# A change to a kernel

A Trainium2 kernel in raw Bass. Each change is traced through the code before it is run; then its result is given, and at the end why.

## The inputs

From the reference program:

~~~python
D_MODEL = 2048
BATCH = 1
SEQ = 256
DEPTH = 2
N_A_LAYERS = DEPTH // 2
N_B_LAYERS = DEPTH - N_A_LAYERS
SSM_WIDTH = D_MODEL // 2
SSM_GROUP = 16
SSM_GROUPS = SSM_WIDTH // SSM_GROUP
SSM_STATE = 64
DT_MIN = 0.001
DT_MAX = 0.1
N_HEADS = 16
HEAD_DIM = 128
N_KV_HEADS = 4
HEADS_PER_KV = N_HEADS // N_KV_HEADS
ATTN_WIDTH = N_HEADS * HEAD_DIM
KV_WIDTH = N_KV_HEADS * HEAD_DIM
N_BRANCH = 3
CMP_BLOCK = 32
CMP_STRIDE = 16
SEL_BLOCK = 64
N_SELECT = 16
WINDOW = 512
Q_BLOCK = 64
B_IN_WIDTH = ATTN_WIDTH * (1 + N_BRANCH) + N_BRANCH * N_HEADS
LN_EPS = 1e-5
DEEPNORM_ALPHA = (2 * DEPTH) ** 0.25
DEEPNORM_BETA = (8 * DEPTH) ** -0.25
MASK_VALUE = -1e30
FORCE_SCORE = 1e6
DEPTH_2 = 1
DIFF_WIDTH = D_MODEL // 2
SB_WIDTH = D_MODEL - DIFF_WIDTH
DIFF_QK_DIM = 64
DIFF_V_DIM = 2 * DIFF_QK_DIM
DIFF_HEADS = DIFF_WIDTH // DIFF_V_DIM
SB_HEAD_DIM = 128
SB_HEADS = SB_WIDTH // SB_HEAD_DIM
D_FF = 4 * D_MODEL
ROPE_THETA = 500000.0
ROPE_FRACTION_DEN = 4
BLOCK_Q = 128
def setup_inputs(seed=0):
    out = dict(first_inputs(seed))
    for name, value in second_inputs(seed + 1).items():
        if name != "x":
            out[name + "_2"] = value
    return out
def setup_inputs(seed=0):
    import zlib
    import numpy as np
    out = dict(_drawn_inputs(seed))
    spreads = {}
    factors = {'a_lam_re': 64.0,
     'a_b_re': 3.596,
     'a_b_im': 3.661,
     'a_c_re': 3.674,
     'a_c_im': 3.496,
     'a_b_glu': 38.178,
     'cmp_pos_k': 61.542,
     'cmp_pos_v': 8.0,
     'lambda_q1_2': 8.0,
     'lambda_k1_2': 8.0}
    for name, (base, spread) in spreads.items():
        noise = np.random.default_rng([zlib.crc32(name.encode()), seed]).standard_normal(out[name].shape)
        drawn = base * np.exp(spread * noise) if base else spread * noise
        out[name] = jnp.asarray(drawn.astype(out[name].dtype))
    for name, factor in factors.items():
        out[name] = (out[name] * factor).astype(out[name].dtype)
    return out
~~~

## The kernel

This version passes the check below. Parts that the changes do not touch are left out, as marked.

~~~python
import math
import numpy as np
import concourse.bass as bass
from concourse import mybir
F32 = mybir.dt.float32
F32R = mybir.dt.float32r
ALU = mybir.AluOpType
ACT = mybir.ActivationFunctionType
AX_X = mybir.AxisListType.X
P = 128
TOK = 256
NT = TOK // P
# ... lines 13 to 20 left out
NST = 32
PH, NB = 4, TOK // 4
QST = NST // 4
# ... lines 24 to 52 left out
ROTARY_AT = [(1, 6), (1, 7), (2, 1), (2, 3), (7, 3), (7, 7), (8, 3), (8, 5)]
# ... lines 54 to 62 left out
    def wait(self, value=None):
# ... lines 64 to 67 left out
_CONST = {}
# ... lines 69 to 75 left out
def constants():
    c = np.zeros((P, CONST_W), np.float32)
    def put(name, value):
        at, width = _CONST[name]
        c[:, at:at + width] = value.reshape(P, width)
# ... lines 81 to 103 left out
def build(nc, ins, out):
# ... lines 105 to 108 left out
    def at(name, shape, dt, offset):
        return nc.alloc_sbuf_tensor_at(name, shape, dt, offset=offset)
# ... lines 111 to 113 left out
    RAW = at("raw", [P, SLOTS, 2, COLS], F32, base)
    WHL = at("w_high_low", [P, 2, SPLIT, 2, COLS], F32R, base + 32 * K1)
    WH, WL = (WHL[:, part, :, :, :] for part in range(2))
    XX = at("x_high_low", [P, KT, 2, TOK], F32R, base + 64 * K1)
    XH, XL = (XX[:, :, part, :] for part in range(2))
    X = at("x_rows", [P, NT, DM], F32, base + 96 * K1)
    HH = at("h_high", [P, KT, TOK], F32R, base + 112 * K1)
    HL = at("h_low", [P, KT, TOK], F32R, base + 128 * K1)
    placed = {}
    def region(start, limit):
        place = [start]
        def take(name, shape, dt=F32):
            size = int(np.prod(shape[1:])) * 4
            t = at(name, shape, dt, base + place[0])
            placed[name] = base + place[0]
# ... lines 129 to 132 left out
    END = 207 * K1 + 500
# ... lines 134 to 143 left out
    STATS = at("ln_stats", [P, NT, 4, 6], F32, placed["param_rows"])
    CS = at("chunk_squares", [P, NT, 4], F32, placed["param_rows"] + 256)
    MV = small("mean_var", [P, NT, 2])
    LDT = at("log_dt_rows", [P, 2], F32, placed["mean_var"])
    RSTD = small("rstd", [P, 8])
    MHALF = small("minus_half", [P, 8])
    TINY = small("tiny", [P, 2])
    MS = small("mean_squares", [P, 8])
    HNC = small("head_gains", [P, 2])
    ssm = region(157 * K1, END)
    UT = ssm("u_cols", [P, CB, PH, NB])
    YT = ssm("y_cols", [P, CB, TOK])
    ZT = ssm("z_cols", [P, CB, TOK])
# ... lines 157 to 169 stand in the diff
    CXC = at("c_powers_compact", [P, 3, 2, QST, 16], F32, placed["z_cols"])
    BASE = at("rotation_base", [P, 2, NST, 16], F32, placed["transposed_tmp"])
    XF = [at("x_cols0", [P, KT // 2, TOK], F32, placed["u_cols"]), at("x_cols1", [P, KT // 2, TOK], F32, base + 112 * K1)]
    CX = [at(f"c_powers{i}", [P, PH, 2, QST, 2, 16], F32, base + (96 + 8 * i) * K1) for i in range(2)]
    GL = at("g_low", [P, CB, TOK], F32R, base + 96 * K1)
    core = region(112 * K1, 144 * K1)
    BT = core("b_rows", [P, QST, 2, P])
    BU = core("block_inputs", [P, 2, QST, NB])
    T1 = core("products_a", [P, 2, QST * NB])
    T2 = core("products_b", [P, 2, QST * NB])
    BB = core("b_powers", [P, 2, QST, PH, 2, 16])
    CC = core("c_compact", [P, 2, NST, 16])
# ... lines 182 to 191 left out
    KVC = at("kv_cmp", [P, 2, 2, CSTRIDE, TOK // CSTRIDE, 2, KVH], F32R, base + 112 * K1)
# ... lines 193 to 209 left out
    GT = at("gate_cols", [P, TOK], F32, placed["probs"])
    GW = at("gate_w", [P, KT, GATES], F32, base + kv_end)
    GWS = [at("gate_w_high", [P, KT, GATES], F32R, base + kv_end + 3 * K1),
           at("gate_w_low", [P, KT, GATES], F32R, base + kv_end + 6 * K1)]
    HN = at("normed_rows", [P, NT, DM], F32, base + 173 * K1)
    GB2 = at("gain_bias", [P, 2, DM], F32, base + 181 * K1)
    SQR = at("row_squares_out", [P, COLS], F32, base + 203 * K1)
# ... lines 217 to 226 left out
    SA, SB, SC = (at(f"stick_{x}", [P, 2, 384], F32, placed[y]) for x, y in zip("abc", ("probs_first", "probs_second", "mixed_cols")))
# ... lines 228 to 233 left out
    RD = at("root_diagonals", [P, NT, P], F32, placed["rotary_tmp"])
    LAM4 = at("lambda_rows", [P, 4, 64], F32, base + 206 * K1)
    LSM = at("lambda_small", [P, 8], F32, base + 207 * K1)
# ... lines 237 to 243 left out
    PAIRS = ACC + BANKS
# ... lines 245 to 247 left out
    slot_used = sem("slot_used")
    acc_free = sem("acc_free")
    act_part = sem("act_part")
# ... lines 251 to 267 left out
    zeroed = sem("zeroed")
    glu_bias = sem("glu_bias")
    ring_full, ring_read = sem("ring_full"), sem("ring_read")
    bb_ready, cx_first, cx_ready = sem("bb_ready"), sem("cx_first"), sem("cx_ready")
    bb_spread, cx_spread = sem("bb_spread"), sem("cx_spread")
    diag_ready, decay_ready = sem("diag_ready"), sem("decay_ready")
    inputs_read, scanned = sem("inputs_read"), sem("scanned")
# ... lines 275 to 315 left out
    def bu_fill(q, ri):
        return q_fill(q + 1) - 3 + ri
# ... lines 318 to 321 left out
    def _(sp):
# ... lines 323 to 341 left out
        for s in range(SLOTS):
            slot(U_AIN, s, rows_cols(A_IN, 2 * P * s, 0))
            if s in (1, 3, 4):
                x_piece(1 + (1, 3, 4).index(s))
# ... lines 346 to 391 left out
        for n in range(12):
            half, kind = divmod(n, 6)
# ... lines 394 to 407 left out
    def _(pe):
# ... lines 409 to 450 left out
        def tile_turn(first, n, rows=0):
            t, b = divmod(n, 4)
            if t:
                pe.wait_ge(tr_tmp, first + PORTIONS.index((0, 4 * b, 4)) + 1)
# ... lines 455 to 468 left out
        def transposes(first, rows, ready=None, i0=0, i1=8):
# ... lines 470 to 506 left out
        def c_turn(n):
# ... lines 508 to 512 left out
            for ri in range(2):
                for cb in range(4):
                    for w in range(2):
                        pick = ID.rearrange("p (s w c) -> p s w c", w=2, c=16)[:, :, w, :]
                        o = bank[64 * w:64 * w + 64, (4 * ri + cb) * 64:(4 * ri + cb + 1) * 64].rearrange("p (s c) -> p s c", c=16)
                        ins_ = nc.tensor.matmul(o, CN[:, ri, 4 * n + cb, :], pick, start=True, stop=True)
# ... lines 519 to 527 left out
        def u_turn():
            bank = ring(u_fill())
            pe.wait_ge(acc_free, 1)
            for st in range(QST):
                s4 = st % 4
                for k in range(PH):
                    ins_ = nc.tensor.matmul(bank[32 * k:32 * k + 32, st * NB:(st + 1) * NB], ID[:, 32 * s4:32 * s4 + 32],
                                            UT[:, st // 4, PH - 1 - k, :], start=True, stop=True)
            ins_.then_inc(ring_full, 1)
        def bu(q):
# ... lines 538 to 542 left out
            for ri in range(2):
                bank = ring(bu_fill(q, ri))
                for st in range(QST):
                    ins_ = nc.tensor.matmul(bank[:, st * NB:(st + 1) * NB], BT[:, st, ri, :], UP[q % 2][:, st, :],
                                            start=True, stop=True)
                ins_.then_inc(ring_full, 1)
        def taps(q):
            pe.wait_ge(cx_first, q + 1)
            pe.wait_ge(cx_spread, q + 1)
            bank = ring(tap_fill(q))
            for cb in range(2):
                for s4 in range(4):
                    st = 4 * cb + s4
                    for ri in range(2):
                        cols = BB[:, ri, st, 0, :, :].rearrange("p w c -> p (w c)")
                        o = bank[32 * s4:32 * s4 + 32, 96 * cb:96 * cb + 96].rearrange("p (d c) -> p d c", d=3)
# ... lines 559 to 564 stand in the diff
            y_ = BK[3].rearrange("p (b t) -> p b t", b=2)
            for cb in range(2):
                nc.tensor.matmul(y_[:, cb, :], DG[:, cb, :], UT[:, 2 * q + cb, :, :].rearrange("p i n -> p (i n)"),
                                 start=cb == 0, stop=False, skip_group_check=True)
            pe.wait_ge(ring_read, tap_fill(q) + 1)
            for cb in range(2):
                for d in range(3):
                    ins_ = nc.tensor.matmul(y_[:, cb, d * NB:3 * NB], KD[:, cb, d, :],
                                            UT[:, 2 * q + cb, 0:3 - d, :].rearrange("p i n -> p (i n)"),
                                            start=False, stop=False, skip_group_check=True)
            ins_.then_inc(taps_done, 1)
        def y(q):
            pe.wait_ge(hs_ready, q + 1)
            y_ = BK[3].rearrange("p (b t) -> p b t", b=2)
            for cb in range(2):
                for i in range(PH):
                    for ri in range(2):
                        for s4 in range(4):
                            st = 4 * cb + s4
                            late = i < PH - 1
                            ins_ = nc.tensor.matmul(y_[32 * s4:32 * s4 + 32, cb, i * NB + late:(i + 1) * NB],
                                                    CX[q % 2][:, i + 1 if late else 0, ri, st, :, :].rearrange("p w c -> p (w c)"),
                                                    H[:, ri, st, 0:NB - late], start=False, stop=ri == 1, skip_group_check=True)
            ins_.then_inc(y_full, 1)
        def beside(tau):
            if tau == 0:
                x_turn(1)
                params_turn(1)
            if tau == 2:
                x_turn(2)
            if tau == 3:
                x_turn(3)
            if tau == 7:
                c_turn(0)
                c_turn(1)
            if tau == 9:
                b_turn(0)
                u_turn()
            if tau == 10:
# ... lines 604 to 609 stand in the diff
                bu(1)
            if tau == 17:
                y(0)
            if tau == 18:
                taps(1)
            if tau == 21:
                b_turn(2)
            if tau == 22:
                bu(2)
            if tau == 23:
                y(1)
            if tau == 24:
                taps(2)
            if tau == 27:
                b_turn(3)
            if tau == 28:
                bu(3)
            if tau == 29:
# ... lines 628 to 633 stand in the diff
            beside(s)
        pe.wait_ge(split_done, TR_X + 8)
        for au in range(1, 4):
            gemm(U_AIN + au, G_AIN + au, "cols", extras=lambda s, au=au: beside(SLOTS * au + s))
        for n, (c, k) in enumerate(GLU_ORDER):
            if k == 0:
                pe.wait_ge(acc_free, G_GLU + c - 1)
            pe.wait_ge(h_ready, k + 1)
            tick(SLOTS * U_GLU + n, n, "cols", (G_GLU + c) % 2, 2 * k, k == 0, k == 3, HH, GL)
            if n == 2:
                y(3)
        for c in range(3):
# ... lines 646 to 661 left out
        for kv_ in range(2):
            for s4 in range(4):
                s = 4 * kv_ + s4
                pe.wait_ge(lo_ready, (U_KV + 3) * SLOTS + s + 1)
                for i8 in range(8):
                    i = 8 * s4 + i8
                    half, i16 = divmod(i, CSTRIDE)
# ... lines 669 to 798 left out
        def diff_scores(n):
            h = n % 4
            if h == 0:
                pe.wait_ge(acc_free, G_QKV + 6 * (n // 4) + 3)
                pe.wait_ge(rot_done, 4 * (n // 4) + 4)
                pe.wait_ge(zeroed, 7)
# ... lines 805 to 881 left out
        for n in range(12):
            j, kind = divmod(n, 6)
# ... lines 884 to 918 left out
        def wide(unit, free, pairs, ready=None, extras=None):
            for s in range(SLOTS):
# ... lines 921 to 924 left out
                for m in range(4):
                    if s == 0 and m % 2 == 0:
                        pe.wait_ge(acc_free, free[m // 2])
                    both = PAIRS[pairs[m // 2]][:, m % 2, :]
                    for j in range(2):
                        nc.tensor.matmul(both, WH[:, k, j, m * P:(m + 1) * P], XX[:, 2 * s + j, :, :].rearrange("p c t -> p (c t)"),
                                         start=s == 0 and j == 0, stop=False, skip_group_check=True)
                    for j in range(2):
                        ins_ = nc.tensor.matmul(both[:, 0:TOK], WL[:, k, j, m * P:(m + 1) * P], XH[:, 2 * s + j, :],
# ... lines 934 to 956 left out
    def _(act):
# ... lines 958 to 1007 left out
        def c_copy(n):
            bank = filled(C_FILL + n)
            for ri in range(2):
                ins_ = nc.scalar.activation(CC[:, ri, 16 * n:16 * n + 16, :].rearrange("p s c -> p (s c)"),
                                            bank[:, 256 * ri:256 * ri + 256], ACT.Copy, scale=-1.0 if ri else 1.0)
            ins_.then_inc(ring_read, 1)
        def c_spread(q):
            act.wait_ge(ring_read, C_FILL + q // 2 + 1)
            if q < 2:
                act.wait_ge(zeroed, 5)
# ... lines 1018 to 1023 left out
        def b_spread(q):
# ... lines 1025 to 1027 left out
            else:
                act.wait_ge(zeroed, 1)
# ... lines 1030 to 1034 left out
        def c_powers_spread(q):
            act.wait_ge(cx_ready, q + 1)
            for w in range(2):
                h = slice(64 * w, 64 * w + 64)
                ins_ = nc.scalar.activation(CX[q % 2][h, 1:4, :, :, w, :].rearrange("p k r s c -> p (k r s) c"),
                                            CXC[h, :, :, :, :].rearrange("p k r s c -> p (k r s) c"), ACT.Copy)
            ins_.then_inc(cx_spread, 1)
# ... lines 1042 to 1050 left out
        def bu_copy(q):
            if q:
                act.wait_ge(inputs_read, q)
            for ri in range(2):
                bank = filled(bu_fill(q, ri))
                nc.scalar.activation(BU[:, ri, :, :].rearrange("p s n -> p (s n)"), bank[:, :], ACT.Copy).then_inc(ring_read, 1)
        def taps_copy(q):
            bank = filled(tap_fill(q))
            if q:
                act.wait_ge(taps_done, q)
            else:
                act.wait_ge(zeroed, 2)
            for s4 in range(4):
                h = slice(32 * s4, 32 * s4 + 32)
                dst = KD.rearrange("p b d c -> p (b d) c")[h, :, 32 * s4:32 * s4 + 32]
                ins_ = nc.scalar.activation(dst, bank[h, 0:192].rearrange("p (a c) -> p a c", c=32), ACT.Copy)
            ins_.then_inc(ring_read, 1)
        def diagonals(q):
            if q:
                act.wait_ge(taps_done, q)
            for cb in range(2):
# ... lines 1072 to 1080 stand in the diff
            if au == 0:
                act.wait_ge(split_done, TR_X + 8)
            for b in range(2):
                ins_ = nc.scalar.activation(UT[:, 4 * au + 2 * b:4 * au + 2 * b + 2, :, :].rearrange("p m i n -> p (m i n)"),
                                            ACC[au][:, b, :], ACT.Copy)
            ins_.then_inc(acc_free, 1)
        def z_epilogue(zu):
            for b in range(2):
                if b == 0:
                    done(SLOTS * (zu + 3))
                nc.scalar.activation(ZT[:, 4 * zu + 2 * b:4 * zu + 2 * b + 2, :].rearrange("p m t -> p (m t)"),
                                     ACC[zu][:, b, :], ACT.Tanh, scale=0.5).then_inc(act_part, 1)
# ... lines 1093 to 1095 left out
        def beside(tau):
            if tau == 0:
                params_copy(1, 1)
                act.wait_ge(params_done, 1)
                nc.scalar.activation(SP[:, 0, :], PT[:, 1, 64:96], ACT.Exp).then_inc(tab_act, 1)
# ... lines 1101 to 1103 left out
            if tau == 1:
                act.wait_ge(tab_dve, 1)
                nc.scalar.activation(SP[:, 1, :], SP[:, 3, :], ACT.Exp)
                nc.scalar.activation(SP[:, 6, :], SP[:, 3, :], ACT.Exp, scale=float(PH)).then_inc(tab_act, 1)
            if tau == 2:
                act.wait_ge(tab_dve, 2)
                nc.scalar.activation(SP[:, 4:6, :], SP[:, 4:6, :], ACT.Sin, scale=SINK).then_inc(tab_act, 1)
                rounded(2, 4)
                x_cols(4, 6)
            if tau == 3:
                x_cols(6, 8)
                rounded(4, 6)
            if tau == 4:
                rounded(6, 8)
            if tau == 6:
                act.wait_ge(params_done, 2)
                diagonals(0)
# ... lines 1121 to 1127 stand in the diff
            if tau == 7:
                c_copy(0)
                c_copy(1)
                c_spread(0)
                c_spread(1)
            if tau == 8:
                u_copy(0)
                b_spread(0)
            if tau == 9:
                b_copy(0)
                u_turned()
            if tau == 10:
                c_powers_spread(0)
                bu_copy(0)
            if tau == 11:
                taps_copy(0)
                diagonals(1)
            if tau == 13:
                b_spread(1)
            if tau == 15:
                b_copy(1)
# ... lines 1149 to 1159 stand in the diff
            if tau == 19:
                b_spread(2)
            if tau == 21:
# ... lines 1163 to 1173 stand in the diff
            if tau == 25:
                b_spread(3)
            if tau == 27:
# ... lines 1177 to 1188 stand in the diff
                high(0)
            beside(tau)
        z_epilogue(1)
        assert seen[0] == 4 * SLOTS + LEAD, seen[0]
        high(0, 2)
        gelu(3)
        high(0, 3)
        for c in range(2):
            if c:
                high(0, 2)
            done(SLOTS * U_GLU + (6, 8)[c])
            for m in range(4):
# ... lines 1201 to 1228 left out
        def kvc_high(n):
            for k in range(4):
                b, half = divmod(k, 2)
# ... lines 1232 to 1238 left out
        unit(first=lambda: kvc_high(0))
        unit(first=lambda: kvc_high(1))
        unit(first=lambda: half_copy(U_KV + 2, G_KV + 2, flat(KS[:, 0:2, :])))
# ... lines 1242 to 1252 left out
        unit(first=comp_rows, extras=comp_hidden)
        unit(first=lambda: half_copy(U_KV + 4, G_KV + 3, VS[:, 0, :]))
        unit(first=lambda: half_copy(U_KV + 5, G_KV + 4, flat(KW[:, 0:2, :])))
        unit(first=lambda: half_copy(U_KV + 6, G_KV + 5, VW[:, 0, :]))
# ... lines 1257 to 1326 left out
        def row_square(i):
            t, c = divmod(i, 4)
# ... lines 1329 to 1344 left out
        def qkv_epilogue(n):
            j, kind = divmod(n, 6)
# ... lines 1347 to 1408 left out
        for n in range(12):
            j, kind = divmod(n, 6)
# ... lines 1411 to 1487 left out
    def _(v):
        steps = Steps(v, dve_steps)
        seen = [SLOTS]
        V = nc.vector
        def low(base_, n=1):
            for _ in range(n):
# ... lines 1494 to 1497 left out
                V.tensor_tensor(WL[:, k, :, :], RAW[:, p % SLOTS, :, :], WH[:, k, :, :].bitcast(F32), ALU.subtract).then_inc(
# ... lines 1499 to 1517 left out
        def split(high, low_, src, sem_=None):
# ... lines 1519 to 1521 left out
            V.tensor_tensor(low_, src, f32(high), ALU.subtract).then_inc(sem_ or split_done, 1)
        def rounding_left(i0, i1):
            for i in range(i0, i1):
                v.wait_ge(xh_ready, i + 1)
                V.tensor_tensor(XL[:, 2 * i:2 * i + 2, :], XF[i // 4][:, 2 * i % 8:2 * i % 8 + 2, :],
                                f32(XH[:, 2 * i:2 * i + 2, :]), ALU.subtract).then_inc(split_done, 1)
        def split_turned(first, i0=0, i1=8):
# ... lines 1529 to 1532 left out
        V.tensor_copy(PR[64:96, 1, :].rearrange("s (w p) -> s w p", w=2), LDT[64:96, :].unsqueeze(2).to_broadcast([32, 2, 64])).then_inc(rows_set, 1)
        TT = lambda o, a, b, op: steps.link(V.tensor_tensor(o, a, b, op))
        TS = lambda o, a, s1, s2, o1, o2: steps.link(V.tensor_scalar(o, a, s1, s2, o1, o2))
        dt, mag, theta, red, w2_ = (SP[:, i, :] for i in (0, 1, 2, 8, 9))
        lr, li = PT[:, 1, 0:32], PT[:, 1, 32:64]
        r_, rh, rl = SP[:, 10, :], SP[:, 12, :], SP[:, 14, :]
        cr, ci, inv, t0, t1, less = (SP[:, i, :] for i in (8, 9, 11, 13, 15, 7))
        def angles():
            v.wait_ge(tab_act, 1)
            V.tensor_tensor(SP[:, 3, :], lr, dt, ALU.mult).then_inc(tab_dve, 1)
            TT(theta, li, dt, ALU.mult)
# ... lines 1544 to 1551 left out
            TT(rl, r_, rh, ALU.subtract)
        def turns(whole, high, low_, sin_, cos_):
            TS(sin_, whole, MAGIC, -MAGIC, ALU.add, ALU.add)
            TT(sin_, high, sin_, ALU.subtract)
            TT(sin_, sin_, low_, ALU.add)
            TS(cos_, whole, 0.25, MAGIC, ALU.add, ALU.add)
            TS(cos_, cos_, -MAGIC, -0.25, ALU.add, ALU.add)
            TT(cos_, high, cos_, ALU.subtract)
            TT(cos_, cos_, low_, ALU.add)
            TS(cos_, cos_, 0.5, -0.5, ALU.min, ALU.max)
            V.tensor_scalar(sin_, sin_, 0.5, -0.5, ALU.min, ALU.max).then_inc(tab_dve, 1)
        def base_products():
            wide = [P, NST, 16]
            for o, f in ((BASE[:, 0, :, :], r_), (T1[:, 0, :].rearrange("p (s a) -> p s a", a=16), rh),
                         (T1[:, 1, :].rearrange("p (s a) -> p s a", a=16), rl)):
                TT(o, f.unsqueeze(2).to_broadcast(wide), const("steps").unsqueeze(1).to_broadcast(wide), ALU.mult)
        def base_turns():
            turns(BASE[:, 0, :, :], T1[:, 0, :].rearrange("p (s a) -> p s a", a=16), T1[:, 1, :].rearrange("p (s a) -> p s a", a=16),
                  BASE[:, 1, :, :], BASE[:, 0, :, :])
        def factors():
            TT(t0, lr, lr, ALU.mult)
            TT(t1, li, li, ALU.mult)
            TT(t0, t0, t1, ALU.add)
            steps.link(V.reciprocal(inv, t0))
            v.wait_ge(tab_act, 3)
            TT(AK[:, 1, 0, :], SP[:, 5, :], mag, ALU.mult)
            TT(AK[:, 1, 1, :], SP[:, 4, :], mag, ALU.mult)
            ar, ai = AK[:, 1, 0, :], AK[:, 1, 1, :]
            TS(less, ar, -1.0, None, ALU.add, ALU.bypass)
            TT(t0, less, lr, ALU.mult)
            TT(t1, ai, li, ALU.mult)
            TT(t0, t0, t1, ALU.add)
            TT(COEF[:, 0, 0, :], t0, inv, ALU.mult)
            TT(t0, ai, lr, ALU.mult)
            TT(t1, less, li, ALU.mult)
            TT(t0, t0, t1, ALU.subtract)
            TT(COEF[:, 0, 1, :], t0, inv, ALU.mult)
        def complex_times(out, a, b, n):
            wide = [P, n, 2, NST]
            steps.inc(V.tensor_tensor(PW[:, 0, 0:n, :, :], a, b[:, 0, :].unsqueeze(1).unsqueeze(1).to_broadcast(wide), ALU.mult))
            TT(PW[:, 1, 0:n, :, :], a, b[:, 1, :].unsqueeze(1).unsqueeze(1).to_broadcast(wide), ALU.mult)
            steps.inc(V.tensor_tensor(out[:, :, 0, :], PW[:, 0, 0:n, 0, :], PW[:, 1, 0:n, 1, :], ALU.subtract))
            TT(out[:, :, 1, :], PW[:, 0, 0:n, 1, :], PW[:, 1, 0:n, 0, :], ALU.add)
# ... lines 1595 to 1598 left out
        def b_powers(q, ri):
            st = slice(8 * q, 8 * q + 8)
            wide = [P, PH, QST, 16]
            if ri == 0:
# ... lines 1603 to 1606 left out
            f = [COEF[:, :, i, st].unsqueeze(3).to_broadcast(wide) for i in range(2)]
            b = [BN[:, i, st, :].unsqueeze(1).to_broadcast(wide) for i in range(2)]
            m = [T2[:, i, :].rearrange("p (k s c) -> p k s c", k=PH, c=16) for i in range(2)]
            steps.inc(V.tensor_tensor(m[0], f[0], b[ri], ALU.mult))
            TT(m[1], f[1], b[1 - ri], ALU.mult)
            ins_ = V.tensor_tensor(BBC[:, ri, :, :, :].rearrange("p s k c -> p k s c"), m[0], m[1], ALU.add if ri else ALU.subtract)
            if ri:
# ... lines 1614 to 1617 left out
        def c_powers(q, ri):
            st = slice(8 * q, 8 * q + 8)
            wide = [P, 3, QST, 16]
            if ri == 0:
                v.wait_ge(ring_read, C_FILL + q // 2 + 1)
                if q:
                    v.wait_ge(cx_spread, q)
            a = [AK[:, 1:4, i, st].unsqueeze(3).to_broadcast(wide) for i in range(2)]
            c = [CC[:, i, st, :].unsqueeze(1).to_broadcast(wide) for i in range(2)]
            m = [T2[:, i, 0:384].rearrange("p (k s c) -> p k s c", k=3, c=16) for i in range(2)]
            steps.inc(V.tensor_tensor(m[0], a[0], c[ri], ALU.mult))
            TT(m[1], a[1], c[1 - ri], ALU.mult)
            ins_ = V.tensor_tensor(CXC[:, :, ri, :, :], m[0], m[1], ALU.subtract if ri else ALU.add)
            if ri:
                ins_.then_inc(cx_ready, 1)
                v.wait_ge(cx_ready, q + 1)
            else:
                steps.link(ins_)
        def rotations(q, i):
            wide = [P, QST, 8, 8]
            st = slice(8 * q, 8 * q + 8)
            if q == 0 and i == 0:
                v.wait_ge(tab_act, 4)
            coarse = [BASE[:, j, st, 8:16].unsqueeze(3).to_broadcast(wide) for j in range(2)]
            fine = [BASE[:, j, st, 0:8].unsqueeze(2).to_broadcast(wide) for j in range(2)]
# ... lines 1643 to 1655 stand in the diff
            if i == 1:
                V.tensor_tensor(T2[:, :, :], sin_, wide2(BU)[:, ::-1, :], ALU.mult).then_inc(inputs_read, 1)
            if i == 2:
                steps.wait()
                v.wait_ge(inputs_read, q + 1)
                steps.inc(V.tensor_tensor(T1[:, 0, :], T1[:, 0, :], T2[:, 0, :], ALU.add))
                steps.link(V.tensor_tensor(T1[:, 1, :], T1[:, 1, :], T2[:, 1, :], ALU.subtract))
# ... lines 1663 to 1675 stand in the diff
                steps.inc(V.tensor_tensor(T1[:, :, :], cos_, T2[:, :, :], ALU.mult))
            if i == 1:
                if q:
                    v.wait_ge(y_full, q)
                steps.inc(V.tensor_tensor(wide2(H), sin_, T2[:, ::-1, :], ALU.mult))
            if i == 2:
                steps.wait()
                steps.inc(V.tensor_tensor(wide2(H)[:, 0, :], T1[:, 0, :], wide2(H)[:, 0, :], ALU.subtract))
                V.tensor_tensor(wide2(H)[:, 1, :], T1[:, 1, :], wide2(H)[:, 1, :], ALU.add).then_inc(hs_ready, 1)
                v.wait_ge(hs_ready, q + 1)
        def inputs(q):
            for i in range(3):
# ... lines 1688 to 1691 left out
        def states_end(q):
            turn_states(q, 1)
            turn_states(q, 2)
        def z_epilogue(zu):
            for b in range(2):
                part()
                zt = flat(ZT[:, 4 * zu + 2 * b:4 * zu + 2 * b + 2, :])
                ins_ = V.scalar_tensor_tensor(zt, zt, 1.0, ACC[zu][:, b, :], ALU.add, ALU.mult)
                if b:
                    ins_.then_inc(acc_free, 1)
                else:
                    steps.inc(ins_)
        def y_split(q):
            v.wait_ge(gelu_done, q + 1)
            if q < 3:
                v.wait_ge(y_full, 3)
            split(HH[:, 2 * q:2 * q + 2, :], GL[:, 2 * q:2 * q + 2, :], YT[:, 2 * q:2 * q + 2, :], h_ready)
        def beside(tau):
            if tau == 0:
                angles()
            if tau == 1:
                turns(r_, rh, rl, SP[:, 4, :], SP[:, 5, :])
# ... lines 1714 to 1721 left out
                factors()
                rounding_left(4, 8)
            if tau == 5:
                powers()
            if tau == 6:
                b_powers(0, 0)
            if tau == 7:
                b_powers(0, 1)
            if tau == 8:
                c_powers(0, 0)
                c_powers(0, 1)
            if tau == 9:
# ... lines 1734 to 1761 stand in the diff
            if tau == 13:
                v.wait_ge(params_done, 2)
                V.tensor_scalar(PT[:, 0, 72:80], PT[:, 0, 72:80], 0.5, None, ALU.mult, ALU.bypass).then_inc(glu_bias, 1)
                v.wait_ge(const_rest, 16)
                steps.inc(V.tensor_copy(ID_R[:, :], const("ident")))
        for tau in range(4 * SLOTS):
            if tau + LEAD >= seen[0]:
                low(0)
# ... lines 1770 to 1776 stand in the diff
        y_split(3)
        low(0, 3)
        for k in range(0, 8, 2):
            g_, z_ = flat(YT[:, k:k + 2, :]), flat(ZT[:, k:k + 2, :])
            steps.inc(V.scalar_tensor_tensor(g_, g_, 0.25, z_, ALU.mult, ALU.mult))
        steps.wait()
        for c in range(2):
            for b in range(2):
                part()
                part()
                g_ = flat(YT[:, 4 * c + 2 * b:4 * c + 2 * b + 2, :])
                ins_ = V.scalar_tensor_tensor(g_, ACC[c][:, b, :], 1.0, g_, ALU.add, ALU.mult)
# ... lines 1789 to 1830 left out
        def tile_normed(t, c):
            xr = X[:, t, c * COLS:(c + 1) * COLS]
            V.tensor_scalar(xr, xr, MV[:, t, 0:1], RSTD[:, t:t + 1], ALU.subtract, ALU.mult).then_inc(tile_rows, 1)
# ... lines 1834 to 1877 left out
        def kvc_add(n):
            pos = (PT[:, 0, 80:112], PT[:, 1, 96:128])[n]
            v.wait_ge(slot_used, SLOTS * (U_KV + n + 1))
            for k in range(4):
                b, half = divmod(k, 2)
                shift = pos[:, CSTRIDE * half:CSTRIDE * (half + 1)].unsqueeze(1).unsqueeze(1).to_broadcast([P, 2, TOK // CSTRIDE, CSTRIDE])
                V.tensor_tensor(kv_pieces(KVS[:, 4 * n + k, :]), kv_pieces(ACC[(G_KV + n) % 2][:, b, :]), shift,
                                ALU.add).then_inc(kv_added if k < 3 else acc_free, 1)
        def kvc_low(n, k):
            b, half = divmod(k, 2)
# ... lines 1888 to 1893 left out
            ins_ = V.tensor_tensor(lo_, kv_pieces(KVS[:, 4 * n + k, :]), f32(hi_), ALU.subtract)
# ... lines 1895 to 1901 left out
        unit(first=lambda: kvc_add(0), extras=kvc_lows(0))
        unit(first=lambda: kvc_add(1), extras=kvc_lows(1))
        unit(first=lambda: half_copy(U_KV + 2, G_KV + 2, flat(KS[:, 2:4, :])))
        unit()
        unit(first=lambda: half_copy(U_KV + 4, G_KV + 3, VS[:, 1, :]))
# ... lines 1907 to 1912 left out
        unit(first=lambda: half_copy(U_KV + 5, G_KV + 4, flat(KW[:, 2:4, :])))
# ... lines 1914 to 1916 left out
        V.tensor_tensor(GWS[1][:, :, :], GW[:, :, :], f32(GWS[0][:, :, :]), ALU.subtract).then_inc(gate_split, 1)
        unit(first=lambda: half_copy(U_KV + 6, G_KV + 5, VW[:, 1, :]))
# ... lines 1919 to 1936 left out
        def group(g, more, base_):
            def maxima(n):
                v.wait_ge(s_full, g * 10 + (n + 1))
                if n < 2:
                    c = CP[:, n, :, :]
                    bias = const("cmp_bias")[:, 16 * n:16 * n + 16].unsqueeze(1).to_broadcast([P, 4, 16])
                    steps.link(V.tensor_tensor(c, BK[n][:, 0:64].rearrange("p (h n) -> p h n", h=4), bias, ALU.add))
                    steps.link(V.tensor_reduce(NM[:, n, 0:4], c, AX_X, ALU.max))
                    V.tensor_tensor(c, c, NM[:, n, 0:4].unsqueeze(2).to_broadcast([P, 4, 16]), ALU.subtract).then_inc(nm_ready, 1)
# ... lines 1946 to 1977 left out
            def z_epilogue(j):
                v.wait_ge(o_read, g * 10 + (2, 6, 10)[j])
                for t in range(NT):
                    v.wait_ge(z_tanh, g * 6 + (2 * j + t + 1))
                    z_ = ZB[:, t, :]
                    ins_ = V.scalar_tensor_tensor(z_, z_, 1.0, ACC[(1 + j) % 2][:, t, :], ALU.add, ALU.mult)
                    if t:
                        ins_.then_inc(acc_free, 1)
                        v.wait_ge(acc_free, g * 4 + (G_NSA + 2 + j))
                    else:
                        steps.link(ins_)
                if j == 0:
                    V.tensor_tensor(YB[:, :, :], ZB[:, :, :], OB[:, 0, :, :], ALU.mult).then_inc(z_used, 1)
                    return
                steps.link(V.tensor_tensor(ZB[:, :, :], ZB[:, :, :], OB[:, j, :, :], ALU.mult))
                v.wait_ge(z_used, g * 3 + j)
                ins_ = V.tensor_tensor(YB[:, :, :], YB[:, :, :], ZB[:, :, :], ALU.add)
                ins_.then_inc(z_used, 1)
                if j == 2:
                    v.wait_ge(z_used, g * 3 + 3)
                    V.tensor_copy(TINY[:, 0:1], TINY[:, 1:2]).then_inc(rows_ready, 1)
            for j in range(3 + more):
                def beside(s, j=j):
# ... lines 2001 to 2007 left out
                    if i == 12:
                        z_epilogue(0)
                unit(base_, first=(lambda j=j: z_epilogue(j - 1)) if j > 1 else None, extras=beside)
            if more:
                q_epilogue(g, g + (parts[0] + 1))
            else:
                z_epilogue(2)
# ... lines 2015 to 2041 left out
        def natural(i):
            t, c = divmod(i, 4)
# ... lines 2044 to 2073 left out
        def lambdas():
            v.wait_ge(lam_act, 1)
            steps.link(V.tensor_tensor(LSM[:, 2:3], LSM[:, 1:2], LSM[:, 0:1], ALU.subtract))
# ... lines 2077 to 2079 left out
        def rotary(n, b):
            d = (DQ, KR)[n % 2][:, 2 * b:2 * b + 2, :]
            wide = [P, 2, TOK]
            v.wait_ge(rot_raw, 2 * n + b + 1)
            steps.link(V.stream_shuffle(flat(RT[:, :, :]), flat(d), PARTNER))
            steps.inc(V.tensor_tensor(RT[:, :, :], RT[:, :, :], const("sin").unsqueeze(1).to_broadcast(wide), ALU.mult))
            steps.link(V.tensor_tensor(d, d, const("cos").unsqueeze(1).to_broadcast(wide), ALU.mult))
            if n % 2:
                for m in range(2):
                    half = slice(64 * m, 64 * m + 64)
                    ins_ = V.tensor_tensor(DK[half, m, 2 * b:2 * b + 2, :], d[half, :, :], RT[half, :, :], ALU.add)
                    if m == 0:
                        steps.inc(ins_)
            else:
                ins_ = V.tensor_tensor(d, d, RT[:, :, :], ALU.add)
            ins_.then_inc(rot_done, 1)
            v.wait_ge(rot_done, 2 * n + b + 1)
# ... lines 2097 to 2099 left out
        def qkv_epilogue(n):
            j, kind = divmod(n, 6)
# ... lines 2102 to 2109 left out
            for b in range(2):
                dst = (SQ if kind == 3 else SK)[:, 2 * b:2 * b + 2, :]
                ins_ = V.scalar_tensor_tensor(dst, ACC[(G_QKV + n) % 2][:, b, :].rearrange("p (m t) -> p m t", m=2),
                                              HD ** -0.5 if kind == 3 else 1.0, RR[:, :].unsqueeze(1).to_broadcast([P, 2, TOK]),
# ... lines 2114 to 2136 left out
        def second_stage(kind, j, i):
            for h in range(4):
# ... lines 2139 to 2170 left out
                else:
                    if j and i == 4 * h + 8:
                        mean_square(order)
                    if i == 4 * h:
# ... lines 2175 to 2178 left out
                        V.scalar_tensor_tensor(a, b, 2.0, s_, ALU.mult, ALU.subtract).then_inc(sb_abs, 1)
                        if j and h >= 2:
                            normed(order - 2)
                    if i == 4 * h + 1:
                        a, b, c = SA[:, r, :], SB[:, r, :], SC[:, r, :]
                        v.wait_ge(sb_act, 3 * n + 2)
                        steps.link(V.tensor_tensor(b, b, a, ALU.subtract))
                        steps.link(V.tensor_tensor(c, b, BK[0][:, 0:384], ALU.subtract))
                        V.tensor_tensor(diagonal(c), diagonal(c), const("strict").unsqueeze(1).to_broadcast([P, 2, P]),
# ... lines 2188 to 2198 left out
        for n in range(12):
            j, kind = divmod(n, 6)
            def beside(s, n=n, j=j, kind=kind):
                if n < 2 and NATURAL[8 * n + s] is not None:
                    natural(NATURAL[8 * n + s])
                if n == 1:
                    if s == 3:
                        root()
                    if s == 4:
                        root_diagonals()
                    if s == 5:
                        rotary_tables()
                if n == 2 and s == 0:
                    lambda_sums()
                if n == 2 and s == 4:
# ... lines 2214 to 2225 stand in the diff
            if n == 0:
                qkv_epilogue(11)
            for i in (2 * n, 2 * n + 1):
                second_stage("sb", 1, i)
        def gained_left(chunk):
            for i in (2 * chunk, 2 * chunk + 1):
                v.wait_ge(tr_tmp, TR_H2 + i + 1)
                for j in range(2):
                    kt = 2 * i + j
                    ins_ = V.scalar_tensor_tensor(XL[:, kt, :], BK[i % 4][:, j * TOK:(j + 1) * TOK], PT[:, 0, 48 + kt:49 + kt],
                                                  f32(XH[:, kt, :]), ALU.mult, ALU.subtract)
                ins_.then_inc(split_done, 1)
# ... lines 2238 to 2258 left out
        def hidden(q, j):
            for b in range(2):
                v.wait_ge(hid_part, q * 8 + (2 * j + b + 1))
                both = PAIRS[b if j % 2 == 0 else 2 + b].rearrange("p m (c t) -> p m c t", c=2)
                sum_ = SUM[:, b, :].rearrange("p (m t) -> p m t", m=2)
                ins_ = V.tensor_tensor(sum_, sum_, both[:, :, 0, :], ALU.add)
# ... lines 2265 to 2277 left out
            for b in range(2):
                kt = 4 * j + 2 * b
                v.wait_ge(hid_high, q * 8 + (2 * j + b + 1))
                V.tensor_tensor(flat(HL[:, kt:kt + 2, :]), HID[:, b, :], f32(flat(HH[:, kt:kt + 2, :])), ALU.subtract).then_inc(h_ready, 1)
# ... lines 2282 to 2330 left out
    def _(pool):
        GP = nc.gpsimd
        steps = Steps(pool, pool_steps)
        GP.memset(PR[:, 0, :], 0.0).then_inc(pool_steps, 1)
        pool.wait_ge(pool_steps, 1)
        tiles = lambda w: w.rearrange("(k p) -> k p", p=P)
        rows = [(PR[0:16, 0, :], tiles(ins["ln_g"][0])), (PR[16:32, 0, :], tiles(ins["ln_b"][0])),
                (PR[32:48, 0, :], tiles(ins["ln1_2"][0])), (PR[48:64, 0, :], tiles(ins["ln2_2"][0])),
                (PR[64:72, 0, :], tiles(ins["a_d"][0])), (PR[72:80, 0, :], tiles(ins["a_b_glu"][0])),
                (PR[80:112, 0, :], ins["cmp_pos_k"])]
        assert len(rows) == PARAM_DMAS
        for dst, src in rows:
            pool.dma_start(dst, src).then_inc(params_in, 16)
        for i, name in enumerate(("diff_head_norm_2", "sb_head_norm_2")):
# ... lines 2345 to 2351 stand in the diff
        def rsqrt(n, t0=0, t1=NT):
            pool.wait_ge(ms_rows, n)
            GP.tensor_tensor(RSTD[:, t0:t1], MS[:, t0:t1], MHALF[:, t0:t1], ALU.pow).then_inc(rstd_rows, 1)
        def gains(dst, name, layer, cols):
            src = ins[name][layer] if layer is not None else ins[name]
            return dst, src[cols].partition_broadcast(P)
        pool.wait_ge(h_ready, 8)
        pool.wait_ge(y_full, 4)
        for i, name in enumerate(("cmp_w2_k", "cmp_w2_v")):
            pool.dma_start(W2[:, i, :], ins[name]).then_inc(kvp_in, 16)
        for half in range(2):
# ... lines 2363 to 2374 left out
            for n in range(4):
# ... lines 2376 to 2378 left out
                steps.link(GP.tensor_tensor(xr, xr, GB[:, 0, part_], ALU.mult))
                pool.wait_ge(slot_used, U_KV * SLOTS + 5 + 16 * half + 4 * n)
                ins_ = GP.tensor_tensor(xr, xr, GB[:, 1, part_], ALU.add)
# ... lines 2382 to 2393 left out
        for m in range(2):
            GP.memset(DK[64 - 64 * m:128 - 64 * m, m, :, :], 0.0).then_inc(zeroed, 1)
            pool.wait_ge(zeroed, 6 + m)
# ... lines 2397 to 2401 left out
        def head_rsqrt(order):
            pool.wait_ge(ms_dve, order + 1)
            r = order % 2
            GP.tensor_tensor(SM[:, r, 20:22], SM[:, r, 18:20], MHALF[:, 0:2], ALU.pow).then_inc(r_pool, 1)
        def second_stage(kind, j, i):
            for h in range(4):
# ... lines 2408 to 2412 left out
                else:
                    if j and i == 4 * h + 8:
                        head_rsqrt(order)
                    if i == 4 * h + 5:
                        pool.wait_ge(sb_act, 3 * n + 3)
                        d = SA[:, n % 2, :].rearrange("p (b q) -> p b q", b=3)[:, 0:3:2, :]
                        GP.tensor_tensor(d, d, const("strict").unsqueeze(1).to_broadcast([P, 2, P]), ALU.mult).then_inc(f_pool, 1)
# ... lines 2420 to 2449 left out
~~~

## The check

Each version is built for the chip and then run in the instruction-level simulator with its race detector on. The run must end, and the outputs must be finite and agree with the reference within bounds. A version can fail by a data race, a semaphore race, a deadlock, NaN or inf, wrong values, a read of memory that it has not written, or a refusal by the build. The simulator fills memory that was never written with NaN and refuses most reads of bytes that still belong to an earlier tile.

## Change 1, to the kernel above

~~~diff
--- before.py
+++ after.py
@@ -157,13 +157,16 @@
     BN = ssm("b_natural", [P, 2, NST, 16])
     RO = ssm("rotations", [P, 2, QST, NB])
     H = ssm("states", [P, 2, QST, NB])
-    DECAY = ssm("decay", [P, 2, QST, NB])
+    DECAY = ssm("decay", [P, QST, NB])
+    RO_SIN = ssm("rotations_sin1", [P, QST, NB])
     KD = ssm("tap_blocks", [P, 2, 3, P])
     DG = ssm("skip_diagonals", [P, 2, P])
     SP = ssm("ssm_params", [P, 16, NST])
     AK = ssm("a_powers", [P, 4, 2, NST])
     COEF = ssm("b_factors", [P, 4, 2, NST])
-    PW = ssm("power_tmp", [P, 2, 3, 2, NST])
+    RO_COS = ssm("rotations_cos1", [P, QST, NB])
+    PW = at("power_tmp", [P, 2, 3, 2, NST], F32, placed["rotations_cos1"])
+    ROT = [(RO[:, 0, :, :], RO[:, 1, :, :]), (RO_COS[:, :, :], RO_SIN[:, :, :])]
     CN = at("c_natural", [P, 2, CB, 64], F32, placed["y_cols"])
     UP = [at(f"u_phases{i}", [P, QST, NB], F32, placed["y_cols"] + (4 + 2 * i) * K1) for i in range(2)]
     BBC = at("b_powers_compact", [P, 2, QST, PH, 16], F32, placed["z_cols"] + 4 * K1)
@@ -559,6 +562,7 @@
                         ins_ = nc.tensor.matmul(o, cols, CX[q % 2][:, 0:3, ri, st, :, :].rearrange("p d w c -> p d (w c)"),
                                                 start=ri == 0, stop=ri == 1)
             ins_.then_inc(ring_full, 1)
+        def inside(q):
             pe.wait_ge(diag_ready, q + 1)
             if q:
                 pe.wait_ge(gelu_done, q)
@@ -604,6 +608,8 @@
                 bu(0)
             if tau == 11:
                 taps(0)
+            if tau in (12, 19, 25):
+                inside((12, 19, 25).index(tau))
             if tau == 15:
                 b_turn(1)
             if tau == 16:
@@ -628,6 +634,7 @@
                 y(2)
             if tau == 30:
                 taps(3)
+                inside(3)
         params_turn(0)
         for s in range(SLOTS):
             whole_tick(s)
@@ -1072,9 +1079,9 @@
                 ins_ = nc.scalar.activation(DG[:, cb, :], ID, ACT.Copy, scale=PT[:, 0, 64 + 2 * q + cb:65 + 2 * q + cb])
             ins_.then_inc(diag_ready, 1)
         def decay(q):
-            if q >= 2:
-                act.wait_ge(scanned, q - 1)
-            nc.scalar.activation(DECAY[:, q % 2, :, 1:NB], SP[:, 6, 8 * q:8 * q + 8].unsqueeze(2).to_broadcast([P, QST, NB - 1]),
+            if q:
+                act.wait_ge(scanned, q)
+            nc.scalar.activation(DECAY[:, :, 1:NB], SP[:, 6, 8 * q:8 * q + 8].unsqueeze(2).to_broadcast([P, QST, NB - 1]),
                                  ACT.Copy).then_inc(decay_ready, 1)
         def u_copy(au):
             done(SLOTS * (au + 1))
@@ -1121,7 +1128,6 @@
                 act.wait_ge(zeroed, 3)
                 act.wait_ge(tab_act, 2)
                 decay(0)
-                decay(1)
             if tau == 5:
                 act.wait_ge(tab_dve, 3)
                 nc.scalar.activation(BASE[:, :, :, :], BASE[:, :, :, :], ACT.Sin, scale=SINK).then_inc(tab_act, 1)
@@ -1149,11 +1155,11 @@
             if tau == 16:
                 u_copy(1)
                 bu_copy(1)
+                c_powers_spread(1)
             if tau == 17:
-                c_powers_spread(1)
                 gelu(0)
                 c_spread(2)
-                decay(2)
+                decay(1)
             if tau == 18:
                 taps_copy(1)
                 diagonals(2)
@@ -1163,11 +1169,11 @@
                 b_copy(2)
             if tau == 22:
                 bu_copy(2)
+                c_powers_spread(2)
             if tau == 23:
-                c_powers_spread(2)
                 gelu(1)
                 c_spread(3)
-                decay(3)
+                decay(2)
             if tau == 24:
                 taps_copy(2)
                 diagonals(3)
@@ -1177,12 +1183,13 @@
                 b_copy(3)
             if tau == 28:
                 bu_copy(3)
+                decay(3)
+                c_powers_spread(3)
+                z_epilogue(0)
             if tau == 29:
-                c_powers_spread(3)
                 gelu(2)
             if tau == 30:
                 taps_copy(3)
-                z_epilogue(0)
         for tau in range(4 * SLOTS):
             p = tau + LEAD
             if p >= seen[0]:
@@ -1643,13 +1650,13 @@
             m = [T2[:, j, :].rearrange("p (s a b) -> p s a b", a=8, b=8) for j in range(2)]
             steps.inc(V.tensor_tensor(m[0], coarse[0], fine[i], ALU.mult))
             TT(m[1], coarse[1], fine[1 - i], ALU.mult)
-            TT(RO[:, i, :, :].rearrange("p s (a b) -> p s a b", a=8), m[0], m[1], ALU.add if i else ALU.subtract)
-        both = [P, 2, QST * NB]
-        cos_ = RO[:, 0, :, :].rearrange("p s n -> p (s n)").unsqueeze(1).to_broadcast(both)
-        sin_ = RO[:, 1, :, :].rearrange("p s n -> p (s n)").unsqueeze(1).to_broadcast(both)
+            TT(ROT[q % 2][i].rearrange("p s (a b) -> p s a b", a=8), m[0], m[1], ALU.add if i else ALU.subtract)
+        def turning(q):
+            return [x.rearrange("p s n -> p (s n)").unsqueeze(1).to_broadcast([P, 2, QST * NB]) for x in ROT[q % 2]]
         def wide2(x):
             return x.rearrange("p r s n -> p r (s n)")
         def turn_inputs(q, i):
+            cos_, sin_ = turning(q)
             if i == 0:
                 v.wait_ge(ring_read, bu_fill(q, 1) + 1)
                 steps.inc(V.tensor_tensor(T1[:, :, :], cos_, wide2(BU), ALU.mult))
@@ -1663,13 +1670,14 @@
         def scan(q):
             v.wait_ge(decay_ready, q + 1)
             for ri in range(2):
-                ins_ = V.tensor_tensor_scan(T2[:, ri, :], DECAY[:, q % 2, :, :].rearrange("p s n -> p (s n)"), T1[:, ri, :],
+                ins_ = V.tensor_tensor_scan(T2[:, ri, :], DECAY[:, :, :].rearrange("p s n -> p (s n)"), T1[:, ri, :],
                                             0.0, ALU.mult, ALU.add)
                 if ri:
                     ins_.then_inc(scanned, 1)
                 else:
                     steps.inc(ins_)
         def turn_states(q, i):
+            cos_, sin_ = turning(q)
             if i == 0:
                 steps.wait()
                 v.wait_ge(scanned, q + 1)
@@ -1734,28 +1742,29 @@
                 rotations(0, 0)
             if tau == 10:
                 rotations(0, 1)
-            if tau == 31:
+            if tau == 30:
                 z_epilogue(0)
-                y_split(1)
+            if tau in (11, 16, 22):
+                rotations((11, 16, 22).index(tau) + 1, 0)
+            if tau in (11, 17, 23):
+                rotations((11, 17, 23).index(tau) + 1, 1)
             for q in range(4):
-                first = 12 + 6 * q
-                if tau == first - 2 and q:
-                    c_powers(q, 0)
-                    c_powers(q, 1)
-                if tau == first - 1 and q:
-                    rotations(q, 0)
-                    rotations(q, 1)
+                first = 12 + 6 * q - (q == 3)
                 if tau == first:
                     if q < 3:
                         b_powers(q + 1, 0)
                         b_powers(q + 1, 1)
                     inputs(q)
-                if tau == first + 2 or (q == 3 and tau == first + 1):
+                if tau == first + 1 and q < 3:
+                    c_powers(q + 1, 0)
+                    c_powers(q + 1, 1)
+                if tau == first + 2 - (q == 3):
                     states(q)
-                if tau == first + 3:
+                if tau == first + 3 - (q == 3):
                     states_end(q)
-            if tau == 30:
+            if tau == 31:
                 y_split(0)
+                y_split(1)
             if tau == 6:
                 steps.inc(V.memset(MHALF[:, :], -0.5))
                 steps.inc(V.memset(TINY[:, :], 0.0))
@@ -1770,7 +1779,6 @@
             beside(tau)
         assert seen[0] == 4 * SLOTS + LEAD, seen[0]
         y_split(2)
-        states_end(3)
         low(0)
         z_epilogue(1)
         low(0)
@@ -2214,12 +2222,12 @@
                     lambdas()
                 if s == 1 and kind in (1, 2):
                     raw_copied(2 * j + kind - 1)
-                if (n, s) in ROTARY_AT:
-                    rotary(*divmod(ROTARY_AT.index((n, s)), 2))
                 if kind >= 3:
                     second_stage("diff", j, 8 * (kind - 3) + s)
                 elif j:
                     second_stage("sb", j - 1, 8 * kind + s)
+                if (n, s) in ROTARY_AT:
+                    rotary(*divmod(ROTARY_AT.index((n, s)), 2))
             unit(first=(lambda n=n: qkv_epilogue(n - 1)) if n else None, extras=beside, ticks=SLOTS if n else SLOTS - 3)
         for n in range(12):
             low(0)
@@ -2345,7 +2353,7 @@
             pool.dma_start(HNC[:, i:i + 1], ins[name][0].rearrange("(p o) -> p o", o=1)).then_inc(hn_in, 16)
         GP.memset(BB[:, :, :, :, :, :], 0.0).then_inc(zeroed, 1)
         GP.memset(KD[:, :, :, :], 0.0).then_inc(zeroed, 1)
-        GP.memset(DECAY[:, :, :, 0:1], 0.0).then_inc(zeroed, 1)
+        GP.memset(DECAY[:, :, 0:1], 0.0).then_inc(zeroed, 1)
         pool.wait_ge(tr_full, TR_X + 8)
         for i in range(2):
             GP.memset(CX[i][:, :, :, :, :, :], 0.0).then_inc(zeroed, 1)
~~~

### Trace

1. Hunks in order.
   - Layout: DECAY is halved, RO_SIN and RO_COS are added, PW is laid over RO_COS, and ROT pairs are added.
   - PE: `taps` is split into `taps` and `inside` (BK[3], DG, KD, diag_ready, gelu_done, taps_done); `inside` runs at 12, 19, 25 and 30.
   - ACT: `decay` has one buffer and waits scanned ≥ q. `decay(1..3)` move to 17, 23, 28, `c_powers_spread(1..3)` to 16, 22, 28, and `z_epilogue(0)` to 28.
   - DVE: rotations go through ROT[q % 2], and `scan` reads the single DECAY. Rotations, c_powers, z_epilogue, y_split and the q = 3 chain are retimed, and the trailing `states_end(3)` goes.
   - DVE, late: `rotary` follows `second_stage`.
   - Pool: the DECAY memset has three dimensions.

2. Space is close to the limit, so it is added in KiB from 157. UT, YT and ZT take 8 each, reaching 181. BN 4 gives 185, RO 4 gives 189, H 4 gives 193, DECAY 2 gives 195, RO_SIN 2 gives 197. KD 3 gives 200, DG 1 gives 201, SP 2 gives 203, AK 1 gives 204, COEF 1 gives 205, RO_COS 2 gives 207. In bytes the end is 211968 against END = 212468, so 500 bytes remain. RO_SIN lies in the old second half of DECAY, and every other old address is unchanged. Only the last 512 bytes are new.

3. Does PW over RO_COS lose data? PW is 2·3·2·32·4 = 1536 bytes, inside 2048. `complex_times` is printed, and `powers()` runs at tau 5. RO_COS is first written by `rotations(1, 0)` at tau 11 on the same engine, with linked steps between. LAM4 at 206 K also overlaps; its load is in left-out lines and is not guessed at.

4. Rotation buffers. q = 0 is written at 9 and 10 into RO, and q = 1 at 11 into the new pair. q = 2 is written at 16 and 17 into RO, whose last reader is `turn_states(0, 1)` at 15; stage 2 follows and ends with `v.wait_ge(hs_ready, q + 1)`. q = 3 is written at 22 and 23 into pair 1, last read at 21 by `states_end(1)`. `inputs(1)` at 18 reads what tau 11 wrote, `inputs(2)` at 24 reads 16 and 17, and `inputs(3)` at 29 reads 22 and 23. Each read finds the right q.

5. T2 is shared scratch. Could the moved `c_powers(q + 1)` at 13, 19, 25 destroy live data? `turn_inputs(q, 2)` leaves its result in T1 and ends with `steps.link`, so T2 is dead then; of T1 and T2, c_powers touches only T2. The scan output must not yet be in T2. The bodies of `inputs` and `states` end in left-out lines 1688 to 1691, so whether `scan` sits in `states` is not printed. The names and the T1-to-T2 flow fit the scan at 14, 20, 26. Nothing printed shows the contrary. Rotations at 16 and 17, and 22 and 23, use T2 after `states_end` and before the next `b_powers`.

6. CXC has one copy. `c_powers(1)` at 13 waits cx_spread ≥ 1 (ACT 10). `c_powers(2)` at 19 waits ≥ 2 (ACT 16). `c_powers(3)` at 25 waits ≥ 3 (ACT 22). The spreads wait cx_ready 2, 3 and 4, raised at 13, 19 and 25. The chain alternates without a cycle.

7. CX reuse. Earlier, cx_ready ≥ 3 came after DVE's wait for y_full ≥ 1 in `states_end(1)`. Now `c_powers(2)` at 19 precedes that wait at 21. Can `c_powers_spread(2)` at ACT 22 overwrite CX[0] while `y(0)` (PE 17) reads it? ACT runs `gelu(0)` at 17, whose body is left out, but it consumes the BK[3] sums that `y(0)` finishes. `c_spread(2)`, also at 17, rewrites CX[0] in the same place as before. PE completes matmuls in order, so the end of `y(0)` also ends `taps(0)`. For q = 3, `gelu(1)` at 23 precedes ACT 28. No loss of order is visible.

8. DECAY. `decay(1)` waits scanned ≥ 1 (DVE 14), `decay(2)` ≥ 2 (DVE 20), `decay(3)` ≥ 3 (DVE 26). The scans at 20, 26 and 30 wait decay_ready 2, 3 and 4 from ACT 17, 23 and 28. `DECAY[:, :, 0:1]` is zeroed by Pool, and ACT writes only 1:NB, so the reset column survives. The broadcast [P, 8, 63] matches.

9. `inside` on PE. `diagonals(1)` at ACT 11 waits taps_done ≥ 1, now raised at PE 12. Tick 12 needs weight parts that ACT and DVE produce LEAD ahead, before their own `beside`; LEAD is not printed, and 1 is enough. `inside(1)` at 19 waits diag_ready 2 (ACT 11), gelu_done 1 (ACT 17) and ring_read (ACT 18, `taps_copy` before `diagonals(2)`). `inside(2)` at 25 is alike. `inside(3)` at 30 waits gelu_done 3 (ACT 29), which needs `y(2)` at PE 29. No ring fill falls between `taps` and `inside`, so fill numbers hold. KD is rewritten only after `taps_done`, and BK[3] only after gelu_done. No wait points backward.

10. `z_epilogue(0)` on ACT writes ZT[0:4], 4 KiB, over CXC (3 KiB). It follows `c_powers_spread(3)` on ACT's strict FIFO queue, the last reader. BBC starts at 4 KiB and is not touched. `done(24)` covers unit 2. DVE takes act_part at 30, after ACT 28; acc_free still counts u0, u1, z0, z1.

11. The q = 3 end. first = 29, so states are at 30 and `states_end(3)` at 31, each called once; the removed call would have been a second. `turn_states(3, 1)` waits y_full 3 from PE 29. `y_split(0)` and `(1)` write HH 112 to 116 K (BT, last read by `bu(3)` at PE 28) and GL in CX[0]; both wait y_full ≥ 3, after `y(2)`. The h_ready order stays 0, 1, 2, 3.

12. `rotary` after `second_stage` matters only for j = 1, at n = 7 and 8. It waits rot_raw; the stick-breaking stage waits sb_act and BK data. The printed waiter on rot_done on PE, `diff_scores`, needs 8 only for the second half, which starts at n = 9. No cycle shows.

13. The new operands are SBUF slices of equal shape on the engines already used, so legality closes. The riskiest access is the earlier `c_powers_spread(2)` into CX[0], ordered on ACT behind `gelu(0)`; next is T2 between inputs and scan. Neither yields a printed fault, so a pass is forecast.

Verdict before the run: it passes the check (chance of passing: 82 in 100).

### Result

The version failed with a data race.

~~~text
RaceCondition: Single-core race (core 0)
WRITE(z_cols_71) without proper synchronization with prior op READ(c_powers_compact_88) which is Activation instruction #141, but this WRITE is only synchronized with Activation instructions through #136.
Prior Instruction I-14774 : ACT Activation wait:S[cx_ready]>=4 out=[dt.float32@c_powers1_93_set+512:[[2048, 64], [32, 48], [1, 16]]] in=[dt.float32@c_powers_compact_88_set:[[768, 64], [1, 768]], 0, 1, 0] func=ActivationFunctionType.Copy 
Current Instruction I-14777 : ACT Activation wait:S[slot_used]>=24 out=[dt.float32@z_cols_71_set:[[2048, 128], [1, 512]]] in=[dt.float32@acc0_set:[[1024, 128], [1, 512]], 0, 0.5, 0] func=ActivationFunctionType.Tanh  update:S[act_part]++1
~~~

## Trying a fix

The message names two ScalarE instructions: I-14777, the first Tanh of `z_epilogue(0)`, writes `z_cols`; #141, the Copy of `c_powers_spread(3)`, reads `c_powers_compact`. CXC is placed at `placed["z_cols"]`, so they share bytes. The Tanh waits only slot_used >= 24, and is ordered after ACT only through #136. The change set this off by moving `z_epilogue(0)` from tau 30 to 28, directly behind the spread. At 30, `taps_copy(3)` came first: its bank is filled by `taps(3)`, which waits cx_spread >= 4. Issue order between these two ACT instructions, on which step 10 relied, proves no completion. Both writes of `z_epilogue(0)` meet the 3 KiB of CXC, so one wait for cx_spread >= 4 before the call supplies the order and keeps the move. The retimed DECAY writes already wait for `scanned`.

~~~diff
--- before.py
+++ after.py
@@ -1186,4 +1186,5 @@
                 decay(3)
                 c_powers_spread(3)
+                act.wait_ge(cx_spread, 4)
                 z_epilogue(0)
             if tau == 29:
~~~

The fourth cx_spread increment comes from the second half's Copy of `c_powers_spread(3)`, the last reader of CXC, and earlier halves precede it. The wait follows its own producer on ACT, which needs only cx_ready 4 from DVE 25, so no cycle arises and no count changes. The remaining risk is a second fault that this one hid: the new placement of RO_COS under `lambda_rows`, whose load is left out, or the retimed end of q = 3. That risk is moderate. Chance of passing: 85 in 100.

The patched version passed the check.

The run confirms that `act.wait_ge(cx_spread, 4)` removes the reported race and that no second fault appears in the check; the patched version was not run on a chip. It cures the fault by ordering the pair, and keeps tick 28 and the rest of the change. Putting `z_epilogue(0)` back behind `taps_copy(3)` at tick 30 would also order it, but would undo that move.

## Why change 1 failed

The rule that decides is that queue order alone does not order two ACT instructions on the same bytes when at least one of them writes; the later one needs a wait that covers the completion of the earlier, or an explicit drain between them. That queue order alone is not enough for this pair comes from the message. Before the change PE's wait in `taps(3)` carried that completion back to ACT through the `ring_full` increment. The body of `filled`, which `taps_copy(3)` calls, is left out and is taken here to wait for that increment. The Trainium skill's ScalarE and PSUM pages give strict FIFO queues and overlapping back-to-back ACTIVATEs, but that does not settle whether a write can overtake an earlier read, so harm on a chip is unclear.

The trace in hindsight. Step 10 went wrong. It found the overlap of `ZT[0:4]` with `CXC` and closed it with "It follows `c_powers_spread(3)` on ACT's strict FIFO queue, the last reader." Issue order was taken for completion.

Asking which wait of the Tanh covers `ins_.then_inc(cx_spread, 1)` would have shown none: `done(24)` waits on `slot_used`, not on the spread. The diff shows the loss, since the removed `z_epilogue(0)` stood after `taps_copy(3)` and the added one does not. Waits of an engine on a semaphore that it raises itself, such as `v.wait_ge(hs_ready, q + 1)`, also show places where this code does not take queue order for completion.

Step 13 consequently ranked the wrong access as riskiest. The space sum of step 2 and the `cx_ready` and `cx_spread` counts of step 6 recount correctly.

To carry over. When an instruction is moved and shares bytes with an earlier one on the same engine (ACT, DVE or Pool), and at least one of the two writes them, check that a wait that covers the earlier one's completion, directly or through another engine, or an explicit drain, still precedes it; an instruction that used to stand between them may have carried that wait through another engine.
